# A change to a kernel

A Trainium2 kernel in Tile. Each change is traced through the code before it is run; then its result is given, and at the end why.

## The inputs

From the reference program:

~~~python
D_MODEL = 1024
BATCH = 1
SEQ = 1024
DEPTH = 2
N_MIXERS = 4
ALPHA = (2 * DEPTH) ** 0.25
BETA = (8 * DEPTH) ** -0.25
LN_EPS = 1e-5
ML_HEADS = 4
ML_DV = D_MODEL // ML_HEADS
ML_DK = ML_DV // 2
ML_CHUNK = 64
ML_IN = 2 * ML_HEADS * ML_DK + 2 * D_MODEL + 4 * ML_HEADS
GLA_HEADS = 4
GLA_DK = D_MODEL // 2 // GLA_HEADS
GLA_DV = D_MODEL // GLA_HEADS
GLA_RANK = 16
GLA_TAU = 16.0
GLA_CHUNK = 32
GLA_IN = 2 * GLA_HEADS * GLA_DK + 2 * D_MODEL + 2 * GLA_RANK
LRU_WIDTH = D_MODEL
LRU_BLOCKS = 4
LRU_BW = LRU_WIDTH // LRU_BLOCKS
CONV_WIDTH = 4
LRU_C = 8.0
LRU_IN = 2 * LRU_WIDTH
MLA_HEADS = 8
MLA_NOPE = 128
MLA_ROPE = 64
MLA_DV = 128
MLA_Q_RANK = 384
MLA_KV_RANK = 256
MLA_IN = MLA_Q_RANK + MLA_KV_RANK + MLA_ROPE
ROPE_THETA = 10000.0
Q_BLOCK = 128
N_EXPERTS = 16
EXPERT_FF = 1024
CAPACITY_FACTOR = 2
N_MLSTM = (DEPTH - 0 + N_MIXERS - 1) // N_MIXERS
N_GLA = (DEPTH - 1 + N_MIXERS - 1) // N_MIXERS
N_LRU = (DEPTH - 2 + N_MIXERS - 1) // N_MIXERS
~~~

The reference program's inputs, by name, type and shape:

~~~text
x: float32 [1, 1024, 1024]
positions: int32 [1, 1024]
mlstm_w_in: float32 [1, 1024, 3088]
mlstm_gate_b: float32 [1, 2, 2, 4]
mlstm_norm_g: float32 [1, 1024]
mlstm_w_out: float32 [1, 1024, 1024]
gla_w_in: float32 [1, 1024, 3104]
gla_gate_w: float32 [1, 2, 16, 512]
gla_gate_b: float32 [1, 2, 512]
gla_norm_g: float32 [1, 1024]
gla_w_out: float32 [1, 1024, 1024]
lru_w_in: float32 [0, 1024, 2048]
lru_conv_w: float32 [0, 4, 1024]
lru_conv_b: float32 [0, 1024]
lru_gate_a_w: float32 [0, 2, 4, 256, 256]
lru_gate_a_b: float32 [0, 2, 1024]
lru_gate_x_w: float32 [0, 2, 4, 256, 256]
lru_gate_x_b: float32 [0, 2, 1024]
lru_lambda: float32 [0, 2, 1024]
lru_w_out: float32 [0, 1024, 1024]
mla_w_in: float32 [0, 1024, 704]
mla_q_norm_g: float32 [0, 384]
mla_kv_norm_g: float32 [0, 256]
mla_w_uq: float32 [0, 384, 1536]
mla_w_ukv: float32 [0, 256, 2048]
mla_w_out: float32 [0, 1024, 1024]
moe_router: float32 [2, 1024, 16]
moe_w_gate: float32 [2, 16, 1024, 1024]
moe_w_up: float32 [2, 16, 1024, 1024]
moe_w_down: float32 [2, 16, 1024, 1024]
ln_g: float32 [2, 2, 1024]
ln_b: float32 [2, 2, 1024]
~~~

## The kernel

This version passes the check below. Parts that the changes do not touch are left out, as marked.

~~~python
import math
from contextlib import ExitStack
import numpy as np
import concourse.bass as bass
import concourse.tile as tile
from concourse import mybir
F32 = mybir.dt.float32
F32R = mybir.dt.float32r
BF = mybir.dt.bfloat16
I32 = mybir.dt.int32
U16 = mybir.dt.uint16
AF = mybir.ActivationFunctionType
ALU = mybir.AluOpType
AX = mybir.AxisListType
PSUM = bass.MemoryType.PSUM
DRAM = bass.MemoryType.DRAM
D = 1024
S = 1024
P = 128
NB = S // P
KC = D // P
NP = 2
H = 4
DK = 128
DV = 256
E = 16
CAP = 128
ALPHA = 4.0 ** 0.25
EPS = 1e-5
EPS2 = EPS / ALPHA ** 2
BIG = -1.0e30
class Trunk:
    def __init__(self, ctx, tc, a, out):
        self.ctx, self.tc, self.nc = ctx, tc, tc.nc
        self.a, self.out = a, out
    def split(self, hi, lo, src, eng=None):
        return [self.nc.scalar.activation(hi, src, AF.Copy).ins,
                (eng or self.nc.vector).tensor_sub(lo, src, hi.bitcast(F32)).ins]
    def mm(self, out, l, r, start, stop):
        return self.nc.tensor.matmul(out, l, r, start=start, stop=stop).ins
    def rsqrt(self, pool, out, var, n, eps=EPS):
        nc = self.nc
        v, t, y = (pool.tile([P, n], F32, name=f"rs_{c}{n}", bufs=2) for c in "vty")
# ... lines 44 to 54 left out
    def rsqrt_log(self, pool, out, var, scale, eps):
        nc = self.nc
        v, t, y = (pool.tile([P, 1], F32, name=f"rl_{c}", bufs=2) for c in "vty")
        nc.scalar.activation(t, var, AF.Ln, bias=self.eps[eps], scale=scale)
        nc.scalar.activation(y, t, AF.Exp, scale=-0.5)
        def newton():
            nc.vector.tensor_scalar(v, var, -0.5 * scale, -0.5 * eps, op0=ALU.mult, op1=ALU.add)
            nc.vector.scalar_tensor_tensor(t, y, v, y, op0=ALU.mult, op1=ALU.mult)
            nc.vector.scalar_tensor_tensor(out, t, 1.5, y, op0=ALU.add, op1=ALU.mult)
        return newton
    def consts(self):
        nc = self.nc
        cp = tp = self.cp
        jp = self.yp.tile([P, P], I32, name="y", bufs=6)
        nc.gpsimd.iota(jp, pattern=[[1, P]], base=0, channel_multiplier=-1)
        self.ident = cp.tile([P, P], F32, name="ident")
# ... lines 71 to 73 left out
        for d, (bad, ok) in enumerate(((ALU.is_lt, ALU.is_ge), (ALU.is_gt, ALU.is_le))):
            m = self.mp.tile([P, P], F32, name=f"bigm{d}")
            nc.vector.tensor_scalar(m, jp, 0.0, BIG, op0=bad, op1=ALU.mult)
            self.bigm.append(m)
            m = cp.tile([P, P], F32, name=f"onem{d}")
            nc.vector.tensor_scalar(m, jp, 0.0, None, op0=ok)
            self.onem.append(m)
        self.tri = cp.tile([P, P], BF, name="tri")
        nc.vector.tensor_scalar(self.tri, jp, 0.0, None, op0=ALU.is_ge)
        self.fold = cp.tile([2 * E, E], F32, name="fold")
        nc.vector.tensor_add(self.fold, self.ident[0:2 * E, 0:E], self.ident[0:2 * E, E:2 * E])
        self.slots = cp.tile([P, P], BF, name="slots")
        nc.gpsimd.iota(self.slots, pattern=[[1, P]], base=0, channel_multiplier=0,
                       allow_small_or_imprecise_dtypes=True)
        pi = tp.tile([P, 1], I32, name="pi")
        nc.gpsimd.iota(pi, pattern=[[0, 1]], base=0, channel_multiplier=1)
        self.pcol = cp.tile([P, 1], F32, name="pcol")
        nc.vector.tensor_copy(self.pcol, pi)
        y = lambda dt=F32: self.yp.tile([P, P], dt, name="y", bufs=6)
# ... lines 93 to 97 left out
        j0 = tp.tile([P, 1], F32, name="j0")
        nc.vector.tensor_scalar(j0, self.pcol, 15.5, None, op0=ALU.is_le)
        nc.vector.tensor_copy(jf, j16)
        self.M = cp.tile([P, P], BF, name="M")
# ... lines 102 to 104 left out
        for i, v in enumerate((EPS, EPS2)):
            self.eps[v] = cp.tile([P, 1], F32, name=f"eps{i}")
            nc.vector.memset(self.eps[v], v)
        j8 = tp.tile([P, 1], F32, name="j8")
        nc.vector.tensor_scalar(j8, j0, -8.0, 8.0, op0=ALU.mult, op1=ALU.add)
        nc.vector.tensor_scalar(same, same, j8, None, op0=ALU.mult)
        self.G = cp.tile([P, P], BF, name="G")
        nc.vector.scalar_tensor_tensor(self.G, low, -7.0, same, op0=ALU.mult, op1=ALU.add)
        self.jv = cp.tile([P, 2], BF, name="jv")
        for i, v in enumerate((4096.0, -0.125)):
            nc.vector.tensor_scalar(self.jv[:, i:i + 1], j0, v, None, op0=ALU.mult)
        nc.vector.tensor_scalar(pi, pi, 4, None, op0=ALU.logical_shift_right)
        self.c0 = cp.tile([P, 1], F32, name="c0")
        nc.vector.tensor_scalar(self.c0, pi, 4096.0, None, op0=ALU.mult)
    def pool(self, name, space=None, side=None):
        kw = dict(name=name, bufs=1)
        if space is not None:
            kw["space"] = space
        if side is not None:
            kw["side"] = side
        if space != DRAM:
            kw["reuse_waits"] = "tile"
        return self.tc.tile_pool(**kw)
    def pt(self, shape=(P, 4, P)):
        return self.pst.tile(list(shape), F32, name="pt", bufs=2)
    def bank(self, n=512):
        if self.po is None:
            return self.psp.tile([P, n], F32, name="pp", bufs=self.pps)
        self.nbank += 1
        return self.po.tile([P, n], F32, name="pq" if self.nbank % 4 > 1 else "po", bufs=2)
    def panel(self, w, c0):
        nc = self.nc
        raw = self.wp.tile([P, KC, P], F32, name="wraw", bufs=2)
        nc.sync.dma_start(raw, w[:, c0:c0 + P].rearrange("(c p) n -> p c n", p=P))
        hi = self.wp.tile([P, KC, P], F32R, name="whi", bufs=3)
        lo = self.wp.tile([P, KC, P], F32R, name="wlo", bufs=3)
        self.split(hi, lo, raw)
        return hi, lo
    def gate_panel(self, w):
        nc = self.nc
        raw = self.wp.tile([P, KC, P], F32, name="wraw", bufs=2)[:, :, 0:16]
        nc.sync.dma_start(raw, w.rearrange("(c p) n -> p c n", p=P))
        hi = self.wp.tile([P, KC, P], F32R, name="whi", bufs=3)
        lo = self.wp.tile([P, KC, P], F32R, name="wlo", bufs=3)
        nc.vector.memset(hi.bitcast(F32), 0.0)
        nc.gpsimd.memset(lo.bitcast(F32), 0.0)
        v = lambda x: x.rearrange("p c (g n) -> p c g n", g=4)
        self.split(v(hi)[:, :, :, 0:4], v(lo)[:, :, :, 0:4], v(raw))
        return hi, lo
    def proj_T(self, pan, use, parts=((0, 512), (512, 1024))):
        for (a, b), ps in zip(parts, self.product_T(pan, parts)):
            use(slice(a, b), ps)
    def product_T(self, pan, parts=((0, 512), (512, 1024))):
        hi, lo = pan
        ps = [self.bank(b - a) for a, b in parts]
        xh, xl = self.xh, self.xl
        for c in range(KC):
            for (l, r, k) in ((hi, xh, 0), (lo, xh, 1), (hi, xl, 2)):
                for f, (a, b) in enumerate(parts):
                    self.mm(ps[f], l[:, c, :], r[c][:, a:b],
                            start=(c == 0 and k == 0), stop=(c == KC - 1 and k == 2))
        return ps
    def panel_v(self, w, h, eng=None):
        parts = []
        c0 = 1024 + h * DV
        for u in range(2):
            raw = self.wp.tile([P, 4, DV], F32, name="wraw", bufs=2)
            self.nc.sync.dma_start(raw, w[u * 512:(u + 1) * 512, c0:c0 + DV].rearrange("(c p) n -> p c n", p=P))
            hi = self.wp.tile([P, 4, DV], F32R, name="whi", bufs=3)
            lo = self.wp.tile([P, 4, DV], F32R, name="wlo", bufs=3)
            self.split(hi, lo, raw, eng)
            parts.append((hi, lo))
        return parts
    def proj_v(self, parts, tb, v):
        ps = self.psp.tile([P, DV], F32, name="pp", bufs=self.pps)
        t = slice(tb * P, (tb + 1) * P)
        for c in range(KC):
            hi, lo = parts[c // 4]
            xh, xl = self.xh[c][:, t], self.xl[c][:, t]
            self.mm(ps, xh, hi[:, c % 4, :], start=(c == 0), stop=False)
            self.mm(ps, xh, lo[:, c % 4, :], start=False, stop=False)
            self.mm(ps, xl, hi[:, c % 4, :], start=False, stop=(c == KC - 1))
        self.split(v[0][:, tb, :DV], v[1][:, tb, :DV], ps)
    def new_v(self, l):
        w = DV if l else DV + 2
        v = [self.mp.tile([P, NB, w], F32R, name=n, bufs=1) for n in ("vh", "vl")]
        if l == 0:
            self.nc.gpsimd.memset(v[0][:, :, DV:].bitcast(F32), 1.0)
            self.nc.gpsimd.memset(v[1][:, :, DV:].bitcast(F32), 0.0)
        return v
    def v_head(self, w, h, l):
        pv = self.panel_v(w, h)
        v = self.new_v(l)
        for tb in range(NB):
            self.proj_v(pv, tb, v)
        return v
    def chunk_parts(self, src, n, scale=None):
        nc = self.nc
        hi = self.mp.tile([P, P], F32R, name=n + "h", bufs=self.ahead + 1)
        lo = self.mp.tile([P, P], F32R, name=n + "l", bufs=self.ahead + 1)
        if scale is None:
            self.split(hi, lo, src)
        else:
            nc.scalar.activation(hi, src, AF.Copy, scale=scale)
            nc.vector.scalar_tensor_tensor(lo, src, scale, hi.bitcast(F32), op0=ALU.mult, op1=ALU.subtract)
        return hi, lo
    def chunk_loop(self, parts, step):
        todo = [(i, d) for i in range(NB) for d in range(2)]
        ready = []
        for n, (i, d) in enumerate(todo):
            while len(ready) <= self.ahead and n + len(ready) < len(todo):
                ready.append(parts(*todo[n + len(ready)]))
            step(i, d, ready.pop(0))
    def mm3(self, out, a, b, start, stop):
        self.mm(out, a[0], b[0], start, False)
        self.mm(out, a[0], b[1], False, False)
        self.mm(out, a[1], b[0], False, stop)
    def qk_head(self, w, h, pq=None):
        nc = self.nc
        q = self.mp.tile([P, S], F32, name="qT", bufs=self.qkv_bufs)
        k = self.mp.tile([P, S], F32, name="kT", bufs=self.qkv_bufs)
        self.proj_T(pq or self.panel(w, h * DK), lambda u, ps: nc.scalar.activation(
            q[:, u], ps, AF.Copy, scale=DK ** -0.5))
        self.proj_T(self.panel(w, 512 + h * DK), lambda u, ps: nc.scalar.activation(k[:, u], ps, AF.Copy))
        return q, k
    def head_stats(self, hs, mv, c):
        st = self.mp.tile([P, 6], F32, name="hn_st", bufs=4)
        self.nc.vector.bn_stats(st, hs[:, c, :])
        self.nc.vector.bn_aggr(mv[:, c, :], st)
    def head_norm(self, h, hs, mv):
        nc = self.nc
        sp = self.mp
        rs = sp.tile([P, NB], F32, name="hn_rs", bufs=2)
        self.rsqrt(sp, rs, mv[:, :, 1], NB)
        for tb in range(NB):
            nc.vector.tensor_scalar(hs[:, tb, :], hs[:, tb, :], mv[:, tb, 0:1], rs[:, tb:tb + 1],
                                    op0=ALU.subtract, op1=ALU.mult)
        y = [self.yp.tile([P, S], F32, name="y", bufs=6) if h < 3 else
             self.yp.tile([P, S], F32, name=f"rb{b}", bufs=1) for b in range(2)]
# ... lines 244 to 254 left out
    def gate_panels(self, w, h):
        return [self.panel(w, 2048 + h * DV + b * P) for b in range(2)]
    def gate_apply(self, c, silu, products):
        nc = self.nc
        for f, ps in enumerate(products):
            u = self.ys[c][:, f * 512:(f + 1) * 512]
            t = self.wp.tile([P, 512], F32, name="th", bufs=1)
            nc.scalar.activation(t, ps, AF.Tanh, scale=0.5)
            if silu:
                nc.vector.scalar_tensor_tensor(t, t, 1.0, ps, op0=ALU.add, op1=ALU.mult)
                nc.vector.tensor_mul(u, u, t)
            else:
                nc.vector.scalar_tensor_tensor(u, t, 1.0, u, op0=ALU.add, op1=ALU.mult)
    def gate_out(self, w, h, silu):
        for b in range(2):
            self.gate_apply(2 * h + b, silu, self.product_T(self.panel(w, 2048 + h * DV + b * P)))
    def mlstm_rows(self, pan, gb):
        nc = self.nc
        mp = self.mp
        T = lambda: self.yp.tile([P, S], F32, name="y", bufs=6)
        bias = mp.tile([P, 1], F32, name="gbias")
        nc.sync.dma_start(bias, gb)
        G = T()
        self.proj_T(pan, lambda u, ps: nc.scalar.activation(G[:, u], ps, AF.Identity, bias=bias))
        mk = self.yp.tile([P, S], BF, name="y", bufs=6)[0:36]
# ... lines 280 to 282 left out
        F, B, M, W = T()[0:36], T()[0:36], T()[0:36], T()[0:36]
        I = G[0:36]
# ... lines 285 to 295 left out
        U, R = I, B
        nc.vector.tensor_sub(U, I, B)
        nc.vector.tensor_sub(R, B, M)
        MP = mp.tile([36, NB], F32, name="MP")
        RE = mp.tile([36, NB], F32, name="RE")
# ... lines 301 to 307 left out
        self.rw = self.dp.tile([2, 2 * H, S], F32, name="rw")
        def store(i, x):
            for d in range(2):
                nc.sync.dma_start(self.rw[i, d * H:(d + 1) * H, :], x[32 * d:32 * d + H])
# ... lines 312 to 315 left out
        WS = F
        nc.vector.tensor_add(c3(WS), c3(U), bc(RE))
        nc.scalar.activation(WS, WS, AF.Exp)
        nc.scalar.activation(M, M, AF.Exp, scale=-1.0)
        yield
        self.cols = []
        for x, n in ((U, "ucol"), (WS, "wscol"), (M, "flcol")):
# ... lines 323 to 325 left out
            col = mp.tile([P, NB, 36], F32, name=n)
            nc.vector.tensor_copy(col, ps)
            self.cols.append(col)
    def mlstm_mix(self, h, q, k, v):
# ... lines 330 to 332 left out
        hs = sp.tile([P, NB, DV], F32, name="hs")
        mv = sp.tile([P, NB, 2], F32, name="hn_mv", bufs=2)
        pr, qw, wc = [], [], []
        for d in range(2):
            r = self.yp.tile([P, S], F32, name=f"rb{d}", bufs=1)
            nc.sync.dma_start(r, self.rw[0, d * H + h:d * H + h + 1, :].to_broadcast([P, S]))
            w = sp.tile([P, S], F32, name=f"wb{d}", bufs=1)
            nc.sync.dma_start(w, self.rw[1, d * H + h:d * H + h + 1, :].to_broadcast([P, S]))
            e = sp.tile([P, NB], F32, name=f"wc{d}", bufs=2)
# ... lines 342 to 357 left out
        C = [sp.tile([P, DV + 2], F32, name=f"C{d}", bufs=1) for d in range(2)]
        Cp = [None, None]
        def parts(i, d):
            c = i if d == 0 else NB - 1 - i
            t = slice(c * P, (c + 1) * P)
            x = {"p": self.chunk_parts(pr[d][:, t], "p")}
            if i:
                x["q"] = self.chunk_parts(qw[d][:, t], "q")
            if i < NB - 1:
                kt = self.pt((P, P))
                nc.tensor.transpose(kt, k[:, t], self.ident)
                x["k"] = self.chunk_parts(kt, "k", wscol[:, c, 32 * d + h:32 * d + h + 1])
            return x
        def step(i, d, x):
# ... lines 372 to 375 left out
            if i < NB - 1:
                kv = self.psn.tile([P, DV + 2], F32, name="pn", bufs=3)
# ... lines 378 to 382 left out
                Cp[d] = [sp.tile([P, DV + 2], F32R, name=f"C{n}{d}", bufs=2) for n in "hl"]
                self.split(*Cp[d], C[d])
            num = self.psn.tile([P, DV + 2], F32, name="pn", bufs=3)
# ... lines 386 to 388 left out
            den = sp.tile([P, 2], F32, name="den", bufs=4)
# ... lines 390 to 400 left out
    def gla_gates(self, w_glr, gw, gb):
# ... lines 402 to 404 left out
        self.la = self.dp.tile([2 * H, DK, S], F32, name="la") if self.general else {}
        gl = self.yp.tile([P, S], F32R, name="y", bufs=6) if self.general else \
            self.mp.tile([P, S], F32R, name="gl")
        wg = self.mp.tile([P, KC, P], F32, name="qT", bufs=self.qkv_bufs)
        nc.gpsimd.dma_start(wg, w_glr.rearrange("(c p) n -> p c n", p=P))
        def weights(j, eng):
            raw = self.mp.tile([P, 2, P], F32, name="gr")
            eng.dma_start(raw, gw.rearrange("p (d h n) -> p d h n", d=2, h=H)[:, :, j])
            W = self.mp.tile([P, 2, P], F32R, name="gw")
            nc.gpsimd.tensor_copy(W, raw)
            nc.gpsimd.tensor_sub(W[32:64], raw[32:64], W[32:64].bitcast(F32))
            return W
        W = weights(0, nc.gpsimd)
        B = self.mp.tile([P, 2 * H], F32, name="gb")
        nc.gpsimd.dma_start(B, gb)
        yield
        pan = self.wp.tile([P, KC, P], F32R, name="whi", bufs=3)
        nc.scalar.activation(pan, wg, AF.Copy)
        nc.vector.tensor_sub(pan[:, :, 96:], wg[:, :, 96:], pan[:, :, 96:].bitcast(F32))
        for i in range(4):
            yield
            u = slice(i * 256, i * 256 + 256)
            ps = self.bank(256)
            for c in range(KC):
                for x in (self.xh, self.xl):
                    self.mm(ps, pan[:, c, :], x[c][:, u], c == 0 and x is self.xh, c == KC - 1 and x is self.xl)
            nc.scalar.activation(gl[:, u], ps, AF.Copy)
            nc.vector.tensor_sub(gl[64:96, u], ps[64:96], gl[64:96, u].bitcast(F32))
        yield
        for i in range(2 * H):
            g = i % 2 * H + i // 2
            if i % 2 == 0:
                yield
            if self.general:
                z, t = (self.yp.tile([P, S], F32, name="y", bufs=6) for _ in range(2))
            else:
                z, t = self.stage(i % 2), self.stage(2 + i % 2)
            for f in range(2):
                u = slice(f * 512, (f + 1) * 512)
                ps = self.psp.tile([P, 512], F32, name="pp", bufs=self.pps)
# ... lines 445 to 454 left out
            if i % 2 and i < 7:
                W = weights(i // 2 + 1, nc.sync)
    def masked_add(self, pr, ps, mask):
        nc = self.nc
        for i in range(0, 4, 2):
            tm = self.mp.tile([P, 2, P], F32, name="prt", bufs=1)
            nc.vector.tensor_mul(tm, ps[:, i:i + 2], mask[:, None, :].to_broadcast([P, 2, P]))
            nc.vector.tensor_add(pr[:, i:i + 2], pr[:, i:i + 2], tm)
    def scores(self, k, q, f):
        ps = self.pt()
        for i in range(4):
            t = slice((f * 4 + i) * P, (f * 4 + i + 1) * P)
            self.mm(ps[:, i, :], k[:, t], q[:, t], True, True)
        return ps
    def gla_fast(self, h, q, k):
# ... lines 470 to 472 left out
        for d in range(2):
            g = d * H + h
            la = self.la.pop(g)
            B = sp.tile([P, S], F32, name=f"wb{d}", bufs=1)
# ... lines 477 to 491 left out
        for f in range(2):
            pr = sp.tile([P, 4, P], F32, name="pr", bufs=2)
# ... lines 494 to 502 left out
    def gla_general(self, h, q, k):
# ... lines 504 to 506 left out
        prs = [sp.tile([P, 4, P], F32, name="pr", bufs=2) for f in range(2)]
# ... lines 508 to 512 left out
        for d in range(2):
            Q = self.yp.tile([P, S], F32, name=f"rb{d}", bufs=1)
            K = sp.tile([P, S], F32, name=f"wb{d}", bufs=1)
            T = sp.tile([P, S], F32, name="gT", bufs=1)
# ... lines 517 to 520 left out
            for lev in range(7):
# ... lines 522 to 533 left out
                T2 = sp.tile([P, m], F32, name=f"gT{lev}", bufs=2 if lev == 6 else 1)
                nc.vector.tensor_mul(T2, w[:, :, 0], w[:, :, 1])
                T = T2
# ... lines 537 to 540 left out
    def level_masks(self):
        nc = self.nc
        sp = self.mp
        self.lmask = [sp.tile([P, 7, P], BF, name=f"lmask{d}") for d in range(2)]
        x = self.yp.tile([P, P], I32, name="y", bufs=6)
        y = self.yp.tile([P, P], I32, name="y", bufs=6)
        z = self.yp.tile([P, P], F32, name="y", bufs=6)
# ... lines 548 to 555 left out
    def gla_mix(self, h, q, k, v):
        nc = self.nc
        sp = self.mp
        hs = sp.tile([P, NB, DV], F32, name="hs")
        mv = sp.tile([P, NB, 2], F32, name="hn_mv", bufs=2)
        general = self.general
        qd, kd, gd, prs = (self.gla_general if general else self.gla_fast)(h, q, k)
        C = [sp.tile([P, DV], F32, name=f"C{d}", bufs=1) for d in range(2)]
# ... lines 564 to 577 left out
        def step(i, d, x):
# ... lines 579 to 581 left out
            if i < NB - 1:
                kv = self.psn.tile([P, DV], F32, name="pn", bufs=2)
                self.mm3(kv, x["k"], vc, True, True)
                Cp[d] = [sp.tile([P, DV], F32R, name=f"C{n}", bufs=3) for n in "hl"]
# ... lines 586 to 598 left out
            if first or i:
                o = self.psn.tile([P, DV], F32, name="pn", bufs=2)
                if first:
                    self.mm3(o, x["p"], vc, True, i == 0)
                if i:
                    self.mm3(o, x["q"], old, not first, True)
            if first:
                nc.vector.tensor_copy(hs[:, c, :], o)
# ... lines 607 to 611 left out
    def mixer(self, l, general=False):
# ... lines 613 to 619 left out
        with self.pool("mp", side="right") as self.mp, ExitStack() as ps:
            def psums():
                self.pps = 4 if l else 3
                self.psp = ps.enter_context(self.pool("psp", PSUM))
                self.psn = ps.enter_context(self.pool("psn", PSUM))
# ... lines 625 to 629 left out
            if l == 0:
                self.ones = self.cp.tile([P, P], BF, name="ones")
# ... lines 632 to 638 left out
                rows = self.mlstm_rows(pg, a["gate_b0"])
                next(rows)
                q, k = self.qk_head(w, 0, pq)
                next(rows, None)
                v = self.v_head(w, 0, l)
            else:
                if general:
                    self.level_masks()
                if not general:
                    self.gb2 = self.ln2_rows(0, self.stage)
                pv = self.panel_v(w, 0, nc.gpsimd)
                v = self.new_v(l)
                src = self.reload_x2() if general else self.ln2(0, False)
                x = next(src)
                gates = self.gla_gates(a["w_glr"], a["gla_gw"], a["gla_gb"])
                next(gates)
                def project(tb):
                    if tb == NB - 1:
                        next(gates)
                    self.proj_v(pv, tb, v)
                    if tb % 2 and tb < NB - 1:
                        next(gates)
                for tb in range(NB):
                    if tb:
                        x = next(src)
                    for f in range(2):
                        pt = self.pt()
# ... lines 666 to 669 left out
                    if tb == 1:
                        with self.tc.issue_after(ins[0]), self.tc.issue_after(ins[1]):
                            next(gates)
                    if tb:
                        project(tb - 1)
                    if tb == NP and not general:
                        ps.close()
                        psums()
                project(NB - 1)
                for _ in range(5 if general else 2):
                    next(gates, None)
                with (ExitStack() if general else self.tc.issue_after(self.last_row)):
                    pq = self.panel(w, 0)
                q, k = self.qk_head(w, 0, pq)
            for h in range(H):
                norm = mix(h, q, k, v)
                if h < 3:
                    norm()
                    q, k = self.qk_head(w, h + 1)
                    if l:
                        next(gates, None)
                    if h:
                        self.gate_out(w, h - 1, l == 1)
# ... lines 693 to 701 left out
    def load_x(self, c0, c1):
        nc, a = self.nc, self.a
        for c in range(c0, c1):
            raw = self.stage(c % 4)
            n = S if c else S // 2
            for i in range(0, S, n):
                u = slice(i, i + n)
                nc.sync.dma_start(raw[:, u], a["xT"][c * P:(c + 1) * P, u])
                self.split(self.xh[c][:, u], self.xl[c][:, u], raw[:, u])
    def wout_chunk(self, w, c, pool, raw):
        nc = self.nc
        nc.sync.dma_start(raw, w[c * P:(c + 1) * P, :])
        hi = pool.tile([P, D], F32R, name="woh", bufs=4)
        lo = pool.tile([P, D], F32R, name="wol", bufs=4)
        g = self.ng[:, c:c + 1]
        nc.scalar.activation(hi, raw, AF.Copy, scale=g)
        nc.vector.scalar_tensor_tensor(lo, raw, g, hi.bitcast(F32), op0=ALU.mult, op1=ALU.subtract)
        return hi, lo
    def bcast_row(self, t, row):
        self.last_row = self.nc.sync.dma_start(t, row[None, :].to_broadcast([P, row.shape[-1]])).ins
        return t
    def router(self, l, bl, po):
        nc, a = self.nc, self.a
        room = bl.tile([P, D], F32, name="xr", bufs=4)
# ... lines 726 to 729 left out
        gb = self.bs.tile([P, KC, 2], F32, name="gb1")
        nc.sync.dma_start(gb[:, :, 0], a["ln_g"][l, 0].rearrange("(c p) -> p c", p=P))
        nc.sync.dma_start(gb[:, :, 1], a["ln_b"][l, 0].rearrange("(c p) -> p c", p=P))
        for i in range(2):
            nc.vector.tensor_mul(ws[:, :, i, :], wr, gb[:, :, i:i + 1].to_broadcast([P, KC, E]))
        self.wrs = self.bs.tile([P, KC, 2 * E], F32R, name="wrs")
        self.split(self.wrs[:, :, 0:E], self.wrs[:, :, E:], ws[:, :, 0, :])
        nc.gpsimd.memset(one, 1.0)
        pr = po.tile([P, 2 * E], F32, name="pm", bufs=1)
        for c in range(KC):
            nc.tensor.matmul(pr, one, ws[:, c].rearrange("p i e -> p (i e)"), start=c == 0, stop=c == KC - 1)
        self.rc = self.bs.tile([P, 2 * E], F32, name="rc")
        nc.vector.tensor_copy(self.rc, pr)
    def out_block(self, l, tb, wo, bl, po, prev):
        nc, a = self.nc, self.a
        t = slice(tb * P, (tb + 1) * P)
        s = bl.tile([P, D], F32, name="xr", bufs=4)
        nc.sync.dma_start(s, (self.x2 if l else a["x"])[t, :])
        yh = self.br.tile([P, KC, P], F32R, name="yh", bufs=2)
        yl = self.br.tile([P, KC, P], F32R, name="yl", bufs=2)
        for c in range(KC):
            self.split(yh[:, c, :], yl[:, c, :], self.ys[c][:, t])
        if tb == 3:
            self.tc.keep_in_program_order(nc.scalar.preload_act_table_set("natural_log_exp_and_others"))
        ps = [self.bank() for _ in range(2)]
        st = self.bs.tile([P, 2, 6], F32, name="ln_st", bufs=2)
        halves = [slice(f * 512, (f + 1) * 512) for f in range(2)]
        steps = self.out_rest(tb, s, st, bl, po)
        def product(c, fs):
            wh, wl = wo[c]
            for (x, r, k) in ((yh, wh, 0), (yh, wl, 1), (yl, wh, 2)):
                for f in fs:
                    self.mm(ps[f], x[:, c, :], r[:, halves[f]], c == 0 and k == 0, c == KC - 1 and k == 2)
        def add(u, f):
            nc.vector.scalar_tensor_tensor(s[:, u], s[:, u], ALPHA, ps[f][:, u.start - f * 512:u.stop - f * 512],
                                           op0=ALU.mult, op1=ALU.add)
        if tb < NB - 1:
            for c in range(KC):
                product(c, (0, 1))
                if c in (1, 3, 7) and prev is not None:
                    next(prev, None)
            for f in range(2):
                add(halves[f], f)
            for f in range(2):
                nc.vector.bn_stats(st[:, f, :], s[:, halves[f]])
            next(steps)
        else:
            for c in range(KC):
                product(c, (0,))
                if c in (1, 4):
                    next(prev)
            add(halves[0], 0)
            nc.vector.bn_stats(st[:, 0, :], s[:, halves[0]])
            for c in range(KC):
                product(c, (1,))
                if c == 5:
                    next(steps)
                    next(prev)
            for i in (512, 768):
                add(slice(i, i + 256), 1)
            nc.vector.bn_stats(st[:, 1, :], s[:, halves[1]])
        return steps
    def out_rest(self, tb, s, st, bl, po):
        nc = self.nc
        t = slice(tb * P, (tb + 1) * P)
        last = tb == NB - 1
        xt = [self.xe.tile([P, KC, P], F32R, name=n) for n in ("ehi", "elo")]
        pl = po.tile([2 * E, P], F32, name="pl", bufs=1)
        mv = self.bs.tile([P, 2], F32, name="ln_mv", bufs=2)
        rs = self.bs.tile([P, 1], F32, name="ln_rs", bufs=2)
        def turn(f, n=4):
            for j in range(f * 4, f * 4 + 4, n):
                pt = self.pt((P, n, P))
                for i in range(n):
                    nc.tensor.transpose(pt[:, i, :], s[:, (j + i) * P:(j + i + 1) * P], self.ident)
                ins = self.split(xt[0][:, j:j + n, :], xt[1][:, j:j + n, :], pt)
            return ins
        def logits(f):
            for k in range(2):
                for c in range(f * 4, f * 4 + 4):
                    self.mm(pl, self.wrs[:, c, :], xt[k][:, c, :], c + k == 0, c + k == KC)
        if last:
            turn(0)
            yield
            logits(0)
            hi = turn(1, 2)
# ... lines 816 to 820 left out
        else:
            nc.vector.bn_aggr(mv, st)
            self.rsqrt(self.bs, rs, mv[:, 1:2], 1)
            yield
            turn(0)
            turn(1)
            yield
            logits(0)
            logits(1)
        ls = self.bs.tile([2 * E, P], F32, name="ls", bufs=2)
        nc.scalar.activation(ls, pl, AF.Copy)
        pm = po.tile([P, E], F32, name="pm", bufs=1)
        nc.tensor.matmul(pm, ls, self.fold, start=True, stop=True)
        lg = self.rq.tile([P, E], F32, name="lg", bufs=2)
        nc.vector.scalar_tensor_tensor(lg, self.rc[:, 0:E], mv[:, 0:1], pm, op0=ALU.mult, op1=ALU.subtract)
        nc.vector.scalar_tensor_tensor(lg, lg, rs, self.rc[:, E:], op0=ALU.mult, op1=ALU.subtract, reverse1=True)
        m = self.bs.tile([P, 1], F32, name="sm_m", bufs=2)
        nc.vector.tensor_reduce(m, lg, axis=AX.X, op=ALU.max, negate=True)
        z = self.bs.tile([P, 1], F32, name="sm_z", bufs=2)
        self.exp = nc.scalar.activation(lg, lg, AF.Exp, bias=m, accum_out=z).ins
        nc.vector.reciprocal(z, z)
        rep = self.rq.tile([P, 8, E], F32, name="rep", bufs=1)
        nc.vector.tensor_scalar(rep, lg[:, None, :].to_broadcast([P, 8, E]), z, None, op0=ALU.mult)
        aff = self.aff[:, tb, :]
        def rows():
            pt = self.pt((P, P))
            nc.tensor.transpose(pt, rep.rearrange("p j e -> p (j e)"), self.ident)
            w = pt.bitcast(U16)
            top = self.rq.tile([P, P], U16, name="top", bufs=2)
            nc.vector.tensor_scalar(top, w[:, 0::2], 15, None, op0=ALU.logical_shift_right)
            ins = nc.vector.scalar_tensor_tensor(self.ah[:, t], w[:, 1::2], 2.0, top, op0=ALU.mult, op1=ALU.add)
            low = lambda: nc.vector.tensor_scalar(self.al[:, t], w[:, 0::2], 32767, None, op0=ALU.bitwise_and)
            if last:
                self.fill.append(low)
            else:
                low()
# ... lines 857 to 860 left out
        tmp = self.rq.tile([P, E], F32, name="tmp", bufs=2)
        def gates():
            nc.vector.tensor_copy(aff, rep[:, 0, :])
            nc.vector.tensor_scalar(tmp, aff, 1.0 / ALPHA, None, op0=ALU.mult)
            for k in (2, 3):
                nc.vector.tensor_copy(aux[:, :, k], tmp)
                nc.vector.tensor_sub(tmp, tmp, aux[:, :, k])
            nc.vector.tensor_copy(aux[:, :, 4], tmp)
        def row(k, u):
            y = s[:, u]
            if k == 0:
                nc.vector.scalar_tensor_tensor(y, y, mv[:, 0:1], self.g1t[:, u], op0=ALU.subtract, op1=ALU.mult)
            else:
                nc.vector.scalar_tensor_tensor(y, y, rs, self.b1t[:, u], op0=ALU.mult, op1=ALU.add)
        def store(eng):
            self.stored = eng.dma_start(self.x1[t, :], s).ins
            if not last:
                eng.dma_start(self.acc[t, :], s)
        if last:
            self.fill += [gates] + [lambda k=k, i=i: row(k, slice(i, i + 256)) for k in range(2) for i in range(0, D, 256)]
            self.store = store
        else:
# ... lines 883 to 885 left out
            store(nc.gpsimd if tb > 4 else nc.sync)
        yield
        if not last:
            rows()
        yield
    def route(self, bl):
        nc = self.nc
# ... lines 893 to 899 left out
        junk = bl.tile([P, S], BF, name="xr", bufs=4)
        half = []
        x, thr = self.ah, CAP - 0.5
        for n in range(2):
            ks = range(12, -1, -3)
            inds = bp.tile([P, 6], BF, name="inds", bufs=2)
            def cands(i, last=False):
                if i == 0:
                    return self.c0
                c = self.pt((P, 1))
                self.mm(c, self.M, self.jv[:, 0:1], True, False)
                if last:
                    self.mm(c, self.M, self.jv[:, 1:2], False, False)
                for m in range(i):
                    self.mm(c, self.G, inds[:, m:m + 1], False, m == i - 1)
                return c
            for i, k in enumerate(ks):
                cnt = bp.tile([P, 1], F32, name="cnt", bufs=2)
                ins = nc.vector.tensor_scalar(junk, x, cands(i), None, op0=ALU.is_ge, op1=ALU.add, accum_out=cnt)
                if n == 1 and i == 0:
                    thr = bp.tile([P, 1], F32, name="thr")
# ... lines 921 to 923 left out
                if self.fill:
                    with self.tc.issue_after(ins.ins):
                        self.fill.pop(0)()
                    if not self.fill:
                        self.store(nc.gpsimd)
            c = cands(len(ks), True)
            if n == 0:
                nb = bp.tile([P, 1], F32, name="nb")
                ins = nc.vector.tensor_scalar(nb, c, -1.0, -0.5, op0=ALU.mult, op1=ALU.add)
                gt = bp.tile([P, 1], F32, name="gt")
                nc.scalar.activation(bl.tile([P, S], BF, name="xr", bufs=4), x, AF.Sign, bias=nb, accum_out=gt)
                with self.tc.issue_after(ins.ins):
                    nc.vector.scalar_tensor_tensor(self.al, x, c, self.al, op0=ALU.is_equal, op1=ALU.mult)
            hb = bp.tile([P, 1], I32, name=f"half{n}")
# ... lines 938 to 940 left out
        lo = bp.tile([P, 1], I32, name="lo")
# ... lines 942 to 944 left out
        ge = self.rq.tile([P, NB, 2, E], BF, name="ge")
        tmp = self.rq.tile([P, NB, E], F32, name="tmp8")
# ... lines 947 to 963 left out
        self.rows0 = self.rows_of(0, bl.tile([P, NB, P], BF, name="xr", bufs=4),
                                  bp.tile([P, 1], I32, name="half0"), bp.tile([P, 1], F32, name="nb"))
        with self.tc.issue_after(self.last_gate):
            ranks(slice(1, E), E - 1)
    def warm(self, n):
        pt = self.pt()
        for _ in range(n):
            self.mm(pt, self.ones, self.ones[:, None, :].to_broadcast([P, 4, P]), True, True)
    def rows_of(self, e, oh, idx, gate):
        nc = self.nc
        for c in range(NB):
            nc.vector.tensor_scalar(oh[:, c, :], self.slots, self.pos[:, c, e:e + 1], None, op0=ALU.is_equal)
        pi = self.pt((P, 5))
        for c in range(NB):
            self.mm(pi, oh[:, c, :], self.aux[:, c, e, :], c == 0, c == NB - 1)
        with nc.allow_low_precision(reason="whole numbers below 1024"):
            nc.vector.tensor_reduce(idx, pi[:, 0:2], axis=AX.X, op=ALU.add)
        self.last_gate = nc.vector.tensor_reduce(gate, pi[:, 2:5], axis=AX.X, op=ALU.add).ins
        return idx, gate
# ... lines 983 to 985 left out
    def weight_units(self, l):
        a = self.a
        g, u, d = (a["moe_w_" + n][l] for n in ("gate", "up", "down"))
        order = []
        for e in range(E):
            order += [(g, e), (u, e)] + [(d, e - 1)] * (e > 0)
        order.append((d, E - 1))
        for m, e in order:
            for q in range(4):
                yield m[e][q * 256:(q + 1) * 256, :].rearrange("(c p) n -> p c n", p=P)
    def slot(self):
        k = self.nfetch % (self.R1 + self.R2)
        self.nfetch += 1
        if k < self.R1:
            return self.ring1.tile([P, 2, D], F32, name="raw1", bufs=self.R1)
        return self.new2[self.order[k - self.R1]]()
    def fetch(self, n, eng=None):
        for _ in range(n):
            src = next(self.units, None)
            if src is None:
                return
            raw = self.slot()
            self.fetched = (eng or self.nc.sync).dma_start(raw, src).ins
            self.raws += [(raw[:, 0, :], False), (raw[:, 1, :], True)]
    def weights(self, eng=None):
        raw, done = self.raws.pop(0)
        self.nhalf += 1
        hi, lo = (self.xe.tile([P, D], F32R, name=n) if self.nhalf % 3 == 1 else
                  self.ep.tile([P, D], F32R, name=n, bufs=2) for n in ("ehi", "elo"))
        self.ends = self.split(hi, lo, raw, eng)
        return hi, lo, done
    def experts(self, ep, pe):
        nc = self.nc
        st = {}
        new = lambda n: ep.tile([P, D], F32, name=n, bufs=2 if n == "xg" else 1)
        parts = lambda n: [ep.tile([P, KC, P], F32R, name=n + i, bufs=1) for i in ("hi", "lo")]
# ... lines 1022 to 1024 left out
        first["oh"] = ep.tile([P, NB, P], BF, name="oh", bufs=1)
# ... lines 1026 to 1029 left out
        def lead(i):
            u, k = halves[list(slots)[i]]
            return nc.gpsimd.dma_start(head[i], self.lead[u][:, k, :]).ins
        def gather(e):
            if e:
                idx, gate = self.rows_of(e, first.pop("oh", None) or ep.tile([P, NB, P], BF, name="oh", bufs=1),
                                         ep.tile([P, 1], I32, name="idx", bufs=5),
                                         ep.tile([P, 1], F32, name="gate", bufs=5))
# ... lines 1038 to 1043 left out
            if e == E - 1:
                rel = st[e]["rel"] = ep.tile([P, NP], F32, name="rel")
# ... lines 1046 to 1048 left out
        def transposed(x, n):
            hi, lo = first.pop(n, None) or parts(n)
            for f in range(2):
                pt = self.pt()
                for i in range(4):
                    nc.tensor.transpose(pt[:, i, :], x[:, (f * 4 + i) * P:(f * 4 + i + 1) * P], self.ident)
                self.ends = self.split(hi[:, f * 4:f * 4 + 4, :], lo[:, f * 4:f * 4 + 4, :], pt)
            return hi, lo
        def pair():
            return [pe.tile([P, 512], F32, name="pe", bufs=4) for _ in range(2)]
        ready = [self.pre]
        self.first_unit = True
        def after(*ins):
            st = ExitStack()
            for i in ins:
                st.enter_context(self.tc.issue_after(i))
            return st
        def product(x, between=None):
            ps = pair()
            for kc in range(KC):
                hi, lo, done = ready.pop(0) if ready else self.weights()
                for (l, r, k) in ((x[0], hi, 0), (x[1], hi, 1), (x[0], lo, 2)):
                    for f in range(2):
                        ins = self.mm(ps[f], l[:, kc, :], r[:, f * 512:(f + 1) * 512],
                                      kc == 0 and k == 0, kc == KC - 1 and k == 2)
                if done and self.first_unit:
                    self.first_unit = False
                elif done:
                    self.fetch(1)
                if kc == 5 and between:
                    between()
            self.tail = ins
            return ps
        def down(e, between=None):
            s = st.pop(e)
            ps = product(s["h"], between)
            o = new("xg" if e == E - 2 else "oe")
            nc.scalar.activation(o[:, :512], ps[0], AF.Copy, scale=s["gate"])
            if e < E - 1:
                nc.scalar.activation(o[:, 512:], ps[1], AF.Copy, scale=s["gate"])
            else:
                nc.vector.tensor_scalar(o[:, 512:], ps[1], s["gate"], None, op0=ALU.mult)
            nc.gpsimd.indirect_dma_start(out=self.acc, out_offset=bass.IndirectOffsetOnAxis(ap=s["idx"][:, :1], axis=0),
                                         in_=o, in_offset=None, compute_op=ALU.add)
            return o
        def parts_of(o, names, bufs):
            hi, lo = (ep.tile([P, D], F32R, name=n, bufs=bufs) for n in names)
            for f in range(2):
                u = slice(f * 512, (f + 1) * 512)
                self.split(hi[:, u], lo[:, u], o[:, u])
            return hi, lo
        def combine(acc, hot, rows):
            sums = []
            for b in range(NP):
                ps = pair()
                for f in range(2):
                    u = slice(f * 512, (f + 1) * 512)
                    nc.tensor.matmul(ps[f], self.ident, acc[:, b, u], start=True, stop=False)
                for k in range(2):
                    for f in range(2):
                        self.mm(ps[f], hot[:, b, :], rows[k][:, f * 512:(f + 1) * 512], False, k == 1)
                sums.append(ps)
            return sums
# ... lines 1112 to 1133 left out
        for e in range(E):
            if e == E - 1:
                hot = ep.tile([P, NP, P], F32R, name="xg", bufs=2)
# ... lines 1137 to 1163 left out
    def ln2_rows(self, l, tile):
        return [self.bcast_row(tile(i), self.a[n][l, 1]) for i, n in enumerate(("ln_g", "ln_b"))]
    def ln2(self, l, final):
        nc, a = self.nc, self.a
        sp = self.lp if final else self.mp
        if final:
            gt, bt = self.ln2_rows(l, lambda i: sp.tile([P, D], F32, name=f"gb{i}"))
            junk = sp.tile([P, D], F32, name="junk")
            xs = [sp.tile([P, D], F32, name="x", bufs=8) for _ in range(NB)]
        else:
            hs = sp.tile([P, NB, DV], F32, name="hs").rearrange("p a b -> p (a b)")
            xs = [self.yp.tile([P, D], F32, name="y", bufs=6) for _ in range(5)]
            xs += [self.stage(i) for i in (2, 3)] + [hs[:, D:]]
            junk = hs[:, :D]
            gt, bt = self.gb2
        for tb, x in enumerate(xs[NP:], NP):
            nc.sync.dma_start(x, self.acc[tb * P:(tb + 1) * P, :])
        halves = [slice(f * 512, (f + 1) * 512) for f in range(2)]
        def stats(tb):
            m = sp.tile([P, 2], F32, name="ln_m", bufs=4)
            rs = sp.tile([P, 1], F32, name="ln_rs", bufs=4)
            src = self.sums[tb] if tb < NP else [xs[tb][:, u] for u in halves]
            if tb < NP:
                st = sp.tile([P, 2, 6], F32, name="ln_st", bufs=2)
# ... lines 1188 to 1196 left out
        def norm(tb, m, rs, newton):
            x = xs[tb]
            if tb < NP:
                for f, u in enumerate(halves):
                    nc.vector.scalar_tensor_tensor(x[:, u], self.sums[tb][f], m[:, 0:1], gt[:, u],
                                                   op0=ALU.subtract, op1=ALU.mult)
# ... lines 1203 to 1211 left out
        def run_ahead(n):
            while len(ready) < n:
                b = next(todo, None)
                if b is None:
                    return
                ready.append(stats(b))
        for tb, x in enumerate(xs):
            if tb >= NP:
                run_ahead(3)
# ... lines 1221 to 1225 left out
            nc.sync.dma_start((self.out if final else self.x2)[tb * P:(tb + 1) * P, :], x)
            yield x
    def stage(self, i):
        if i < 2:
            return self.yp.tile([P, S], F32, name=f"rb{i}", bufs=1)
        return self.mp.tile([P, S], F32, name=f"wb{i - 2}", bufs=1)
    def reload_x2(self):
        for tb in range(NB):
            x = self.yp.tile([P, D], F32, name="y", bufs=6)
            self.nc.sync.dma_start(x, self.x2[tb * P:(tb + 1) * P, :])
            yield x
    def layer(self, l, general=False):
        nc, a = self.nc, self.a
        p = "gla" if l else "mlstm"
        right, left, rows = ExitStack(), ExitStack(), ExitStack()
        with right:
            self.yp = right.enter_context(self.pool("yp", side="right"))
            with left:
                self.wp = left.enter_context(self.pool("wp"))
                xp = left.enter_context(self.pool("xp"))
                self.xhT = xp.tile([P, KC, S], F32R, name="xh")
                self.xlT = xp.tile([P, KC, S], F32R, name="xl")
# ... lines 1248 to 1250 left out
                self.br = right.enter_context(self.pool("br", side="right"))
                self.po = po = rows.enter_context(self.pool("po", PSUM))
                for n, shape in (("pm", [P, 2 * E]), ("pl", [2 * E, P])):
                    po.tile(shape, F32, name=n)
                for n in ("pq", "po"):
                    po.tile([P, 512], F32, name=n, bufs=2)
                self.nbank = -1
                self.ng = self.br.tile([P, KC], F32, name="ng")
                nc.sync.dma_start(self.ng, a[p + "_norm_g"][0].rearrange("(c p) -> p c", p=P))
                nc.vector.tensor_scalar(self.ng, self.ng, 0.5, None, op0=ALU.mult)
                wo = [self.wout_chunk(a[p + "_w_out"][0], c, self.br,
                                      self.wp.tile([P, D], F32, name="wraw", bufs=2)) for c in range(4)]
# ... lines 1263 to 1267 left out
            with self.pool("bs") as self.bs, self.pool("bl") as bl, self.pool("bw") as bw:
                wo += [self.wout_chunk(a[p + "_w_out"][0], c, bw, bl.tile([P, D], F32, name="xr", bufs=4))
                       for c in range(4, 8)]
                self.pos = self.rp.tile([P, NB, E], F32, name="pos")
                self.aux = self.rp.tile([P, NB, E, 5], BF, name="aux")
                self.ah = rq.tile([P, S], U16, name="ah")
                self.al = rq.tile([P, S], U16, name="al")
                self.aff = rq.tile([P, NB, E], F32, name="aff")
                for c in range(NB):
                    nc.gpsimd.memset(self.aux[:, c, :, 0], float(c * P))
                nc.gpsimd.tensor_copy(self.aux[:, :, :, 1], self.pcol[:, :, None].to_broadcast([P, NB, E]))
                self.router(l, bl, po)
                self.g1t = self.bcast_row(bl.tile([P, D], F32, name="g1t"), a["ln_g"][l, 0])
                self.b1t = self.bcast_row(bl.tile([P, D], F32, name="b1t"), a["ln_b"][l, 0])
                units = list(self.weight_units(l))
                self.lead = [units.pop(i) for i in sorted(self.apart, reverse=True)][::-1]
                self.units, self.nfetch, self.raws = iter(units), 0, []
                prev = None
                for tb in range(NB):
                    prev = self.out_block(l, tb, wo, bl, po, prev)
                    if tb == 1:
                        self.fetch(self.R1)
                for _ in prev:
                    pass
                self.route(bl)
            rows.close()
            self.po = None
        self.pe = ExitStack()
        pe = self.pe.enter_context(self.pool("pe", PSUM, "right"))
        with self.pool("ring2", side="right") as self.ring2, self.pool("ep", side="right") as ep:
            new = lambda i: self.ring2.tile([P, 2, D], F32, name=f"raw2{i}")
            first = [new(i) for i in range(self.R2)]
            self.new2 = [lambda i=i, f=[t]: f.pop() if f else new(i) for i, t in enumerate(first)]
            self.fetch(self.R2)
            self.experts(ep, pe)
        self.lst.close()
    def decay_flag(self):
        nc = self.nc
        with self.pool("fl") as fp:
            m = fp.tile([P, 1], F32, name="fl_m")
            nc.vector.tensor_reduce(m, self.gend, axis=AX.XY, op=ALU.min)
            pt = self.pt((1, P))
            nc.tensor.transpose(pt, m, self.ident)
            r = fp.tile([1, 1], F32, name="fl_r")
            nc.vector.tensor_reduce(r, pt, axis=AX.X, op=ALU.min)
            nc.vector.tensor_scalar(self.flag, r, self.limit, None, op0=ALU.is_lt)
    def finish(self):
        with self.pool("lp") as self.lp:
            for _ in self.ln2(1, True):
                pass
    limit = math.exp(-60.0)
    def run(self):
        nc, tc = self.nc, self.tc
        self.lst, self.po = ExitStack(), None
        self.cp = self.ctx.enter_context(self.pool("consts"))
        self.dp = self.ctx.enter_context(self.pool("dr", DRAM))
        self.pst = self.ctx.enter_context(self.pool("pst", PSUM))
        self.x1 = self.dp.tile([S, D], F32, name="x1")
        self.x2 = self.dp.tile([S, D], F32, name="x2")
        self.acc = self.dp.tile([S, D], F32, name="acc")
        self.gend = self.cp.tile([P, 2 * H, NB], F32, name="gend")
        self.flag = self.cp.tile([1, 1], I32, name="flag")
# ... lines 1330 to 1371 left out
def kernel(**inputs):
# ... lines 1373 to 1376 left out
    a = {n: nc.dram_tensor(f"in_{n}_dram", v.shape, mybir.dt.from_np(v.dtype), kind="ExternalInput").ap()
         for n, v in arrays.items()}
    out = nc.dram_tensor("out_0_dram", (S, D), F32, kind="ExternalOutput").ap()
# ... lines 1380 to 1385 left out
~~~

## The check

Each version is built for the chip and then run in the instruction-level simulator with its race detector on. The run must end, and the outputs must be finite and agree with the reference within bounds. A version can fail by a data race, a semaphore race, a deadlock, NaN or inf, wrong values, a read of memory that it has not written, or a refusal by the build. The simulator fills memory that was never written with NaN and refuses most reads of bytes that still belong to an earlier tile. Tile gives a tile its slot at its first write; tiles of one tag take their slots in the order in which the code first writes them, while other ready work may be reordered; a deadlock over slots is found when the kernel is built.

## Change 1, to the kernel above

~~~diff
--- before.py
+++ after.py
@@ -740,7 +740,7 @@
             nc.tensor.matmul(pr, one, ws[:, c].rearrange("p i e -> p (i e)"), start=c == 0, stop=c == KC - 1)
         self.rc = self.bs.tile([P, 2 * E], F32, name="rc")
         nc.vector.tensor_copy(self.rc, pr)
-    def out_block(self, l, tb, wo, bl, po, prev):
+    def out_block(self, l, tb, wo, bl, po):
         nc, a = self.nc, self.a
         t = slice(tb * P, (tb + 1) * P)
         s = bl.tile([P, D], F32, name="xr", bufs=4)
@@ -765,9 +765,11 @@
                                            op0=ALU.mult, op1=ALU.add)
         if tb < NB - 1:
             for c in range(KC):
+                if c == KC // 2:
+                    yield
                 product(c, (0, 1))
-                if c in (1, 3, 7) and prev is not None:
-                    next(prev, None)
+                if tb and c in ((5, 6, 7) if tb == 1 else (1, 3, 7)):
+                    next(self.prev, None)
             for f in range(2):
                 add(halves[f], f)
             for f in range(2):
@@ -777,18 +779,18 @@
             for c in range(KC):
                 product(c, (0,))
                 if c in (1, 4):
-                    next(prev)
+                    next(self.prev)
             add(halves[0], 0)
             nc.vector.bn_stats(st[:, 0, :], s[:, halves[0]])
             for c in range(KC):
                 product(c, (1,))
                 if c == 5:
                     next(steps)
-                    next(prev)
+                    next(self.prev)
             for i in (512, 768):
                 add(slice(i, i + 256), 1)
             nc.vector.bn_stats(st[:, 1, :], s[:, halves[1]])
-        return steps
+        self.prev = steps
     def out_rest(self, tb, s, st, bl, po):
         nc = self.nc
         t = slice(tb * P, (tb + 1) * P)
@@ -1282,12 +1284,16 @@
                 units = list(self.weight_units(l))
                 self.lead = [units.pop(i) for i in sorted(self.apart, reverse=True)][::-1]
                 self.units, self.nfetch, self.raws = iter(units), 0, []
-                prev = None
-                for tb in range(NB):
-                    prev = self.out_block(l, tb, wo, bl, po, prev)
+                self.prev = None
+                blocks = [self.out_block(l, tb, wo, bl, po) for tb in range(NB)]
+                for tb in range(2):
+                    next(blocks[tb])
+                for tb, block in enumerate(blocks):
+                    for _ in block:
+                        pass
                     if tb == 1:
                         self.fetch(self.R1)
-                for _ in prev:
+                for _ in self.prev:
                     pass
                 self.route(bl)
             rows.close()
~~~

### Trace

1. The diff, hunk by hunk.
- `out_block` loses the parameter `prev` and becomes a generator, since its body now has a `yield`.
- In the branch for `tb < NB - 1`, a `yield` stands before `product(4, ...)`. The advances of the previous block's tail move to c = 5, 6, 7 for tb = 1, and stay at 1, 3, 7 for tb = 2 to 6.
- In the last block, `next(prev)` becomes `next(self.prev)`. `return steps` becomes `self.prev = steps`.
- `layer` builds eight generators, advances blocks 0 and 1 to their yield, then runs each one to its end. `fetch(self.R1)` stays after block 1, and `for _ in self.prev` drains the last tail.
- Touched by order only: tags `xr` (4), `yh`/`yl` (2), `po`/`pq` (2 each), `ln_st` (2), `ehi`/`elo` in `xe`, `pl` and `pm` (1), and `pt` (2). No shape or index changes.

2. Python control flow. Creating a generator runs nothing, so `self.bank()` and the tiles of block 2 are not touched when `blocks` is built.
- `next(blocks[0])` runs the load of `s`, eight splits, two banks and products c = 0 to 3, then yields. `next(blocks[1])` does the same.
- The main loop resumes block 0 at `product(4, ...)`, after its only yield, and ends it with `self.prev = steps`. Block 1 resumes likewise.
- For blocks 2 to 6, `for _ in block` passes through the yield at once.
- Could block 7 stop short or raise? It takes the `else` branch, which has no yield, so the first advance runs the whole body and ends in StopIteration, which `for` absorbs. The two bare `next(blocks[tb])` calls only reach tb 0 and 1, which do yield.

3. Does each tail get all its advances? A non-last `out_rest` has yields after `rsqrt`, after `turn(0)`/`turn(1)`, after the store, and after `rows()`. Its own block makes one advance, `next(steps)`; three are left.
- Tail 0: block 1 advances it after products 5, 6 and 7. These give the turns, then logits, softmax and store, then `rows()`. All three run after block 0 finished, because block 1 yielded before c = 4. `self.prev` is tail 0 at that time.
- Tail 3, a middle one: block 4 advances it at c = 1, 3, 7, as before.
- Tail 6: block 7 advances it at c = 1 and 4 of the first pass and c = 5 of the second, three in all. A bare `next` cannot raise, because a fourth yield exists.
- Block 0: `if tb and ...` is false, so `self.prev = None` is never given to `next`.
- Tail 7: one advance in block 7, the rest in `for _ in self.prev`. No tail is dropped.

4. PSUM banks. Do blocks 0 and 1, now both open, share a bank? `bank` picks `"pq" if self.nbank % 4 > 1 else "po"`. Counting from `nbank = -1`, draws 0 and 1 are `po` (two slots) and draws 2 and 3 are `pq` (two slots); blocks 0 and 1 draw consecutive pairs. If hidden lines drew some pairs first, two consecutive pairs would still have different tags.
- Each tile is [128, 512] fp32, 2 KiB, a whole bank. The Trainium skill's PSUM page says a `first_mm` clears written-bits over the whole bank of its output; here block 1's starts clear only banks of its own, so block 0's partial sums after c = 3 survive. Products c = 4 to 7 of block 0 have start false and accumulate onto them.
- Block 2 draws block 0's tag again. Its slots are freed by block 0's `add(halves[f], f)`, which is emitted before block 2 starts. The four banks, two `pt`, `pm` and `pl` make eight, unchanged.

5. `yh` and `yl`, bufs 2. Block 0's pair and block 1's pair are alive together, two slots for two tiles. A third is first written in block 2. Its slot waits for block 0's matmuls c = 0 to 7, all emitted earlier. No cycle arises, because nothing in block 0 waits for block 2.

6. `xr`, bufs 4. First-write order is four weight raws, the router's room, then s0, s1, s2 and so on, as before. Does the new order make a later s wait on something behind it?
- s1 is loaded before block 0 ends; the slots it can take belonged to weight raws or to the router, whose readers precede all blocks.
- s2 is loaded after tail 0 has emitted its store at c = 6 of block 1. At most s0 to s2 are live in DMA terms, inside four slots.
- s7 and the tiles of `route` follow as before.

7. Weights. Products c = 0 to 3 read `wo[0..3]`, and c = 4 to 7 read the four of `bw`. All eight chunks are kept under bufs=4 per pool, with no later write of those tags in the loop. Holding them over two blocks costs nothing new.

8. Small tiles. `ln_st`: st0 and st1 are both created before either is written. Since the slot comes at the first write, st0 takes one in block 0 and st1 one in block 1. st0's reader is `bn_aggr(mv, st)` in `next(steps)` of block 0. `ln_mv` and `ln_rs` are still written in the order of blocks.
- `ehi`/`elo` of `xe`: tail 0 writes them at c = 5 of block 1 and reads them in `logits` at c = 6. Tail 1 writes them in block 2. Single slots suffice.
- `pl` holds tail 0's logits until `activation(ls, pl)`, in the same advance. `pm`: the router's tile is copied to `rc` before any block; `pm` of tail 0 comes later.

9. Could the in-order TensorE stream close a loop? Transposes of s0 at c = 5 of block 1 need the adds of block 0, which need block 0's product 7, ahead on the same queue. `pt` slots are freed here by reads on ScalarE and VectorE, such as the splits, which depend on nothing later. Advancing tail 0 at c = 5 only puts block 1's products 4 and 5 between.

10. Data order in DRAM and across tiles. `self.stored` and the writes to `x1` and `acc` cover separate rows per block. `self.x2` for layer 1 is only read here. Block 1's splits read `self.ys[c][:, t]`, whose producers precede block 0, which already reads all eight c. No producer moves behind a consumer.

11. The remaining hooks. The table preload at `tb == 3` and the `fill`/`store` work of the last block keep their position. Lines inside `out_rest` and `layer` are left out, and no printed line uses the old `prev`. `self.prev` does not clash with `self.pre`.

12. Weighing. No operand, shape or engine changes. The riskiest new access is block 1's accumulation opened between the halves of block 0's; it is closed by the `po`/`pq` choice in `bank`, which gives the pairs separate banks. The arithmetic is the same sums in the same order per bank. The forecast is that the version passes.

Verdict before the run: it passes the check (chance of passing: 93 in 100).

### Result

The version passed the check.

## Why change 1 passed

A near version read memory that it had not written, or went out of bounds:

~~~text
RuntimeError: Attempt to read data for sbuf tensor ah_4866 (id: 812) accessed memory that's potentially conflicting with
  - xh_77 (line 1248, 
~~~

From that version to this one:

~~~diff
--- before.py
+++ after.py
@@ -769,5 +769,5 @@
                     yield
                 product(c, (0, 1))
-                if c in (1, 3, 7) and self.prev is not None:
+                if tb and c in ((5, 6, 7) if tb == 1 else (1, 3, 7)):
                     next(self.prev, None)
             for f in range(2):
~~~

The easiest break was the tail of block 0. After its own `next(steps)`, a non-last `out_rest` still owes three advances: the turns; logits through the store; then `rows()`, which writes `self.ah[:, t]`. `self.prev = steps` replaces the reference, so an undrained tail is lost.

Block 1 now runs products 0 to 3 before block 0 has set `self.prev`. The line `if tb and c in ((5, 6, 7) if tb == 1 else (1, 3, 7)):` puts all three advances in block 1's second half, after block 0 has ended.

The near version kept `if c in (1, 3, 7) and self.prev is not None:`. At c = 1 and 3 of block 1 `self.prev` was still None, so tail 0 got one advance, at c = 7, and was then overwritten. Its `rows()` never ran, so columns 0 to 127 of `ah` were never written. The message fits: a read of `ah_4866` met bytes that still belonged to `xh_77`. The message names neither the columns nor the reader; the searches over `self.ah` in `route` are the likely reader. The rule comes from the code: a generator's remaining code runs only if something advances it.

The trace in hindsight. Step 3 decided it: it counted four yields, gave one advance to the block itself and three to block 1 after products 5, 6 and 7, and noted that block 1 yields before c = 4. The near version fails on exactly that count, one advance instead of three. The result settles the doubt of step 4 about hidden draws from `bank`, and the left-out lines of `out_rest`, `router` and `layer` on which steps 6 and 11 lean, as far as the simulator goes; nothing was run on a chip.

To carry over. When a loop of blocks that advance a shared generator is itself split and interleaved, count for each block how many advances the previous tail receives while the shared reference points at it, since an undrained tail silently drops its writes.
